# A change to a kernel

A Trainium2 kernel in raw Bass. Each change is traced through the code before it is run; then its result is given, and at the end why.

## The inputs

From the reference program:

~~~python
D_MODEL = 1024
BATCH = 1
SEQ = 256
DEPTH = 1
ATTN_HEADS = 8
HEAD_DIM = 64
ATTN_WIDTH = ATTN_HEADS * HEAD_DIM
Q_BLOCK = 128
POOL_WINDOWS = (2, 4, 8, 16)
POOL_GROUPS = len(POOL_WINDOWS)
POOL_WIDTH = D_MODEL - ATTN_WIDTH
POOL_GROUP_DIM = POOL_WIDTH // POOL_GROUPS
IN_WIDTH = 3 * ATTN_WIDTH + ATTN_HEADS + POOL_WIDTH
N_EXPERT_GROUPS = 4
EXPERTS_PER_GROUP = 8
TOP_K_EXPERT = 2
D_EXPERT = 256
N_MOD = 6
EPS = 1e-6
NEG_INF = -1e30
FGATE_BIAS_INIT = 3.0
CHUNK = 64
SB_HEADS = 8
SB_HEAD_DIM = 64
SB_WIDTH = SB_HEADS * SB_HEAD_DIM
HG_HEADS = 4
HG_HEAD_DIM = 128
HG_WIDTH = HG_HEADS * HG_HEAD_DIM
N_BRANCH = 2
D_FF = 4 * D_MODEL
IN_COLS = 3 * SB_WIDTH + 4 * HG_WIDTH + N_BRANCH * D_MODEL
_drawn_inputs = setup_inputs
def setup_inputs(seed=0):
    out = dict(first_inputs(seed))
    for name, value in second_inputs(seed + 1).items():
        if name != "x":
            out[name + "_2"] = value
    return out
def setup_inputs(seed=0):
    import zlib
    import numpy as np
    out = dict(_drawn_inputs(seed))
    spreads = {}
    factors = {'norm_mix_g': 6.121,
     'norm_ffn_g': 4.22,
     'b_fgate': 47.405,
     'b_router_group': 8.0,
     'b_router_expert': 8.0,
     'b_gate_2': 6.14,
     'lb_logits_2': 3.237,
     'hg_norm_g_2': 3.585}
    for name, (base, spread) in spreads.items():
        noise = np.random.default_rng([zlib.crc32(name.encode()), seed]).standard_normal(out[name].shape)
        drawn = base * np.exp(spread * noise) if base else spread * noise
        out[name] = __import__('jax').numpy.asarray(drawn.astype(out[name].dtype))
    for name, factor in factors.items():
        out[name] = (out[name] * factor).astype(out[name].dtype)
    return out
~~~

## The kernel

This version passes the check below. Parts that the changes do not touch are left out, as marked.

~~~python
import concourse.bass as bass
from concourse import mybir
from contextlib import ExitStack, contextmanager
import numpy as np
D = 1024
NE = 32
LIM = 32
MORE = 64
NR = 5
NS = 4
CONSTS = [("ident", 128), ("o32", 128), ("eps", 1), ("su", 128), ("ones", 128), ("neg", 256), ("maskA", 8),
          ("iota1", 64), ("desc", 8), ("ui", 128), ("negst", 128), ("hgm", 1024), ("reset", 256), ("st01", 128)]
NCONST = sum(n for _, n in CONSTS)
# ... lines 14 to 50 left out
        self.sem, self.n = sem, 0
# ... lines 52 to 56 left out
    def last(self):
        return self.sem, self.n
class Uncounted:
    def then_inc(self, sem, n):
        return self
# ... lines 62 to 75 left out
def flat(x):
    return x.rearrange("p a b -> p (a b)")
def build(nc, a, out):
    fp, fr, i32 = mybir.dt.float32, mybir.dt.float32r, mybir.dt.int32
    ACT, ALU, AX = mybir.ActivationFunctionType, mybir.AluOpType, mybir.AxisListType
    root = ExitStack()
    with root:
        def tensors(ctx):
            return lambda name, shape, dt=fp: ctx.enter_context(nc.sbuf_tensor(name, shape, dt))
        def sem(name):
            return root.enter_context(nc.semaphore(name))
        sb = tensors(root)
        psum = root.enter_context(nc.psum_tensor("psum", [128, 4096], fp))
        ps = [psum[:, 512 * i:512 * i + 512] for i in range(8)]
# ... lines 90 to 95 left out
        cst = sb("cst", [128, NCONST])
        C, o_ = {}, 0
# ... lines 98 to 100 left out
        X = sb("X", [128, 2, 1024])
        GT = sb("GT", [128, 2048])
        GTM, GTF = GT[:, 0:1024], GT[:, 1024:2048]
        both = ExitStack()
        XH = tensors(both)("XH", [128, 8, 256], fr)
        XL = tensors(both)("XL", [128, 8, 256], fr)
        both.close()
        overlay = ExitStack()
# ... lines 109 to 126 stand in the diff
        flag = sb("flag", [1, 1], i32)
        wgt = sb("wgt", [128, 2, 2])
        p1 = ExitStack()
        t1 = tensors(p1)
        xn = t1("xn", [128, 2, 1024])
        bfg = t1("bfg", [128, 8])
        wf = t1("wf", [128, 8, 8])
        psc = t1("psc", [128, 4])
# ... lines 135 to 139 left out
        bands = t1("bands", [128, 4, 384])
        pw = t1("pw", [128, 4, 128])
# ... lines 142 to 144 left out
        lf = t1("lf", [128, 2, 8])
        lt = t1("lt", [128, 2, 8])
# ... lines 147 to 158 stand in the diff
        OH = [t2(f"OH{i}", [128, 2, 32]) for i in range(2)]
# ... lines 160 to 166 left out
        RL = t2("RL", [128, 2, 36])
        ym = t2("ym", [128, 2, 1024])
        XNH = t2("XNH", [128, 2, 1024], fr)
# ... lines 170 to 177 stand in the diff
        ac = [XT[:, 6 + i, :] for i in range(2)]
# ... lines 179 to 185 stand in the diff
        XS = t2("XS", [128, 2, 64], fr)
        W1 = ym[:, 1, 0:128].rearrange("p (a b) -> p a b", a=2)
# ... lines 188 to 238 left out
        w_in, w_out = a["w_in_t"], a["w_out_t"]
        pieces = []
        def ada(b, k):
            return "ada", a["w_ada"], b, k
        def dense(w, b, k):
# ... lines 244 to 252 stand in the diff
            if y < NE // 4:
# ... lines 254 to 275 left out
        ring = [r[:, :] for r in raw]
        turns = [(E0 + k) % NR for k in range(NR)] + [NR + k + NS * h for k in range(NS) for h in range(2)] + [13, 14]
        slot, use, earlier, in_slot, last_exp = [], [], [], {}, {}
# ... lines 279 to 286 left out
            in_slot[k] = i
# ... lines 288 to 299 stand in the diff
        x_go = {n: sem(f"x_go_{n}") for n in ("pe", "act", "dve", "pool")}
        steps = []
        def counter(name):
            steps.append(Steps(sem(name)))
# ... lines 304 to 310 stand in the diff
        x_pe, x_act, x_dve = counter("x_pe"), counter("x_act"), counter("x_dve")
# ... lines 312 to 314 left out
        def at(name):
            if counting[0]:
                return Steps.count.get(name, (hi_made.sem, 1))
            return Steps.count[name]
        def landed(i):
            return raw_landed[slot[i]], 16 * use[i]
        def loaded(name):
            return small[name], 16
        cur = {}
        bank_of, holder = {}, {}
        class Banks:
            def __init__(self, ids):
                self.ids, self.k = ids, 0
            def take(self, e, name):
                k = self.ids[self.k % len(self.ids)]
                self.k += 1
                if k in holder:
                    e.wait_ge(*at(("read", holder[k])))
                holder[k] = name
                bank_of[name] = k
                return ps[k]
        def bank(name):
            return ps[bank_of.get(name, 0)]
        def mm(e, o, l, r, start, stop):
            return e.matmul(o, l, r, start=start, stop=stop, skip_group_check=True)
        def mm3(e, o, l, r, start, stop):
            mm(e, o, l[0], r[0], start, False)
            mm(e, o, l[0], r[1], False, False)
            return mm(e, o, l[1], r[0], False, stop)
        def turn(e, o, x, p=128):
            return e.transpose(o, x, C["ident"][0:p, 0:p])
        def b3(x, n):
            return x.rearrange("p (a b) -> p a b", b=1).broadcast_to([128, x.shape[1], n])
        def row2(x):
            return x.rearrange("p (a b) -> p a b", a=1).broadcast_to([128, 2, x.shape[1]])
        def sp_load(e, upto):
            while cur["sp"] < min(upto, NP):
                i = cur["sp"]
                cur["sp"] += 1
                kind, w, b, k = pieces[i]
                r = ring[slot[i]]
                if earlier[i] is not None:
                    e.wait_ge(*at(("freed", earlier[i])))
                if kind == "exp":
                    if slot[i] >= NR:
                        e.wait_ge(*at(("wread", 8 + (slot[i] - NR) % NS if slot[i] < NR + 2 * NS else 11)))
                    e.dma_start(r, w[b, :, 2048 * k:2048 * k + 2048]).then_inc(raw_landed[slot[i]], 16)
                else:
                    e.dma_start(r, w[b, k, :, :]).then_inc(raw_landed[slot[i]], 16)
        def sp_small(e, name, dst, src):
            e.dma_start(dst, src).then_inc(small[name], 16)
        def act_pieces(e, upto):
            while cur["act"] < upto:
                i = cur["act"]
                cur["act"] += 1
                kind, w, b, k = pieces[i]
                r = ring[slot[i]]
                if kind == "w":
                    j = split_no[i]
                    e.wait_ge(*landed(i))
                    if E1 <= i < E1 + NS:
                        e.wait_ge(*at(("freed", last_exp[NR + j % NS])))
# ... lines 377 to 397 stand in the diff
            e.wait_ge(*at(("hi", j)))
            if E1 <= i < E1 + NS:
                e.wait_ge(*at(("freed", last_exp[NR + NS + j % NS])))
            e.tensor_tensor(wlo[j % NS][:, :], ring[slot[i]], whi[j % NS][:, :], ALU.subtract).then_inc(
                *steps_(("lo", j), ("freed", i)))
        def pool_pieces(e, upto):
            while cur["pool"] < upto:
                i = cur["pool"]
                cur["pool"] += 1
                kind, w, b, k = pieces[i]
                r = ring[slot[i]]
# ... lines 409 to 428 stand in the diff
                cur["dve"] += 1
                kind, w, b, k = pieces[i]
                r = ring[slot[i]]
                if kind == "w" and not low_on_pool(i):
                    low_part(e, i, lo_dve)
# ... lines 434 to 446 stand in the diff
        def pe_rows(e, banks, b, k):
            i = ai[(b, k)]
            p = banks.take(e, ("ada_rows", b)) if k == 0 else bank(("ada_rows", b))
            e.wait_ge(*at("crep"))
            e.wait_ge(*landed(i))
            for c in range(4):
# ... lines 453 to 469 stand in the diff
            e.wait_ge(*steps_.last())
            e.activation(rs[:, t:t + 1], ss[:, t:t + 1], ACT.Ln, bias=C["eps"], scale=1.0 / D).then_inc(*steps_())
            e.wait_ge(*steps_.last())
            e.activation(rs[:, t:t + 1], rs[:, t:t + 1], ACT.Exp, scale=-0.5).then_inc(*steps_((name, "rs", t)))
        def dve_scale(e, t, dst, steps_, name):
            e.wait_ge(*at((name, "rs", t)))
            e.tensor_scalar(dst[:, t, :], X[:, t, :], rs[:, t:t + 1], None, ALU.mult).then_inc(*steps_((name, "xn", t)))
        def pe_turn(e, banks, src, q, steps_, name):
# ... lines 478 to 484 stand in the diff
        def dve_columns(e, acols, bcols, steps_, name, parts=True):
            for q in range(4):
                p = bank((name, q))
                e.wait_ge(*at((name, "turned", q)))
                for c in (2 * q, 2 * q + 1):
                    s = p[:, 256 * (c % 2):256 * (c % 2) + 256]
                    if bcols is None:
                        i = e.tensor_scalar(XT[:, c, :], s, acols[:, c:c + 1], None, ALU.mult)
                    else:
                        i = e.tensor_scalar(XT[:, c, :], s, acols[:, c:c + 1], bcols[:, c:c + 1], ALU.mult, ALU.add)
                    i.then_inc(*steps_(*[(name, "T", q), ("read", (name, q))] if c % 2 else []))
                if parts and q:
                    dve_low(e, q - 1, steps_, name)
            if parts:
                dve_low(e, 3, steps_, name)
# ... lines 500 to 502 left out
            e.tensor_tensor(XL[:, sl, :], XT[:, sl, :], XH[:, sl, :], ALU.subtract).then_inc(*steps_((name, "ready", q)))
        def act_high(e, steps_, name, qs=range(4)):
# ... lines 505 to 533 left out
        def feature_major(e, banks, j, xname, steps_, name, between=None):
# ... lines 535 to 549 left out
        def token_major(e, banks, j, xname, steps_, name, between=None):
# ... lines 551 to 572 left out
        def sp_mixer(e):
# ... lines 574 to 583 left out
            sp_small(e, "bands", bands[:, :, :].rearrange("p a b -> p (a b)"), a["bands"])
# ... lines 585 to 591 stand in the diff
            e.preload_act_table_set("natural_log_exp_and_others")
            e.wait_ge(*loaded("c"))
            e.activation(ce[:, :], cc[:, :], ACT.Exp, scale=-1.0).then_inc(*mix_act("ce"))
# ... lines 595 to 610 left out
            e.activation(lf[:, :, :], lt[:, :, :], ACT.Abs).then_inc(*mix_act())
            e.wait_ge(*mix_act.last())
# ... lines 613 to 649 stand in the diff
            if h >= 4:
                e.wait_ge(*at(("p_turned", h - 4)))
# ... lines 652 to 657 stand in the diff
        def act_pooled(e, g):
            e.wait_ge(*at(("mixed", g)))
            e.activation(XH[:, 4 + g, :], dT[:, g, :], ACT.Copy).then_inc(*mix_act(("catH", 4 + g)))
# ... lines 661 to 666 left out
        def dve_mixer(e):
# ... lines 668 to 673 left out
            e.tensor_tensor(cact[:, :], cc[:, :], ce[:, :], ALU.mult).then_inc(*mix_dve("cact"))
# ... lines 675 to 682 left out
                e.tensor_copy(flat(XT[:, 2 * q:2 * q + 2, :]), bank(("n1", q))[:, :]).then_inc(*mix_dve(("read", ("n1", q))))
# ... lines 684 to 689 left out
            e.tensor_copy(one[:, :], C["ident"]).then_inc(*mix_dve())
            e.wait_ge(*loaded("cst"))
            e.tensor_scalar(late[:, 0:128], C["neg"][:, 128:256], -1.0, None, ALU.mult).then_inc(*mix_dve())
            e.tensor_scalar(late[:, 128:384], C["neg"], -1.0, None, ALU.mult).then_inc(*mix_dve("late"))
            dve_ada(e, 1)
# ... lines 695 to 709 stand in the diff
            dve_pieces(e, 17)
# ... lines 711 to 714 left out
            e.tensor_copy(FF[:, :, 0:8], Fh[:, :, :]).then_inc(*mix_dve())
            e.tensor_tensor(FF[:, :, 8:16], pf, Fh[:, :, :], ALU.subtract).then_inc(*mix_dve(("read", "cum"), "FF"))
            p = bank("frow")
# ... lines 718 to 738 stand in the diff
            dve_scale_probs(e, 5)
            dve_scores(e, 6)
            dve_scores(e, 7)
            dve_cat(e, 0)
# ... lines 743 to 752 stand in the diff
            dve_probs(e, 6)
            dve_probs(e, 7)
# ... lines 755 to 771 stand in the diff
            e.wait_ge(*at(("mod", 2 + half)))
            e.wait_ge(*loaded("g"))
# ... lines 774 to 813 left out
        def pe_mixer(e):
# ... lines 815 to 836 left out
            e.wait_ge(*loaded("wf"))
            for t in range(2):
                for c in range(8):
# ... lines 840 to 845 stand in the diff
            for t in range(2):
# ... lines 847 to 854 left out
            e.wait_ge(*at("FF"))
# ... lines 856 to 883 stand in the diff
            pe_win(e, rest, 0)
# ... lines 885 to 915 stand in the diff
                for q in range(2):
# ... lines 917 to 919 left out
                e.wait_ge(*at("SEL"))
# ... lines 921 to 927 stand in the diff
                    i = mm(e, p[r][:, o:o + n_], qT[rows_, n, 128 * t:128 * t + 128], kT[rows_, n, 0:n_], False, t == 1)
            i.then_inc(*mix_pe(("scored", n)))
# ... lines 930 to 946 left out
        def pe_band(e, banks, g):
# ... lines 948 to 953 left out
            mm(e, p[:, 128:256], ut[:, 1, us], bands[:, g, 256:384], False, True).then_inc(*mix_pe(("band", g)))
        def pe_win(e, banks, g):
            p = banks.take(e, ("win", g))
# ... lines 957 to 994 stand in the diff
            e.activation(r2[4][:, :], r2[4][:, :], ACT.Exp).then_inc(*moe_act("ev_exp"))
# ... lines 996 to 1012 left out
        def act_gather(e, g, q):
# ... lines 1014 to 1017 left out
            for c in (2 * q, 2 * q + 1):
                e.activation(G[g % 2][:, c, :], p[:, 256 * (c % 2):256 * (c % 2) + 256], ACT.Identity, bias=BF[:, c:c + 1],
                             scale=AF[:, c:c + 1]).then_inc(*moe_act(*[("read", ("g", g, q)), ("G", g, q)] if c % 2 else []))
        def pool_moe(e):
            for n in X1:
# ... lines 1023 to 1045 stand in the diff
                if y:
# ... lines 1047 to 1060 left out
                if y:
# ... lines 1062 to 1068 stand in the diff
            step = rt_dve
            def first_max(src, n, mx_, hot):
# ... lines 1071 to 1075 left out
                e.tensor_tensor(hot[:, :, :], hot[:, :, :], row2(C["desc"][:, 8 - n:8]), ALU.mult).then_inc(*step())
                e.wait_ge(*step.last())
# ... lines 1078 to 1088 stand in the diff
            oh8 = r4[0][:, :, :].rearrange("p t g -> p (t g)").rearrange("p (a b) -> p a b", b=1).broadcast_to([128, 8, 8])
# ... lines 1090 to 1101 left out
            for i in range(2):
                for t in range(2):
                    e.tensor_tensor(OH[i][:, t, :].rearrange("p (g x) -> p g x", g=4), b3(r4[0][:, t, :], 8),
                                    r8[1 + 2 * i][:, t, :].rearrange("p (a b) -> p a b", a=1).broadcast_to([128, 4, 8]),
# ... lines 1106 to 1111 stand in the diff
            e.tensor_copy(CN[:, :], p[:, 64:96]).then_inc(*step(("read", "rank")))
# ... lines 1113 to 1118 left out
            e.tensor_tensor(r2[4][:, :], r2[2][:, :], r2[1][:, :], ALU.subtract).then_inc(*step("ev_diff"))
# ... lines 1120 to 1137 left out
        def dve_weights(e):
# ... lines 1139 to 1152 left out
            for i in range(2):
                e.tensor_tensor(OH[i][:, :, :], OH[i][:, :, :], b3(wgt[:, i, :], 32), ALU.mult).then_inc(*step())
# ... lines 1155 to 1176 stand in the diff
            mm(e, p[:, 32:64], C["ones"], MK[:, 0, :], True, False)
# ... lines 1178 to 1187 stand in the diff
                    p = pe_gate_up(e, ub.take(e, ("gu", y)), y, 0)
# ... lines 1189 to 1220 left out
        def pe_combine(e, y):
# ... lines 1222 to 1227 left out
            x.then_inc(*moe_pe(("combined", y)))
# ... lines 1229 to 1236 stand in the diff
                mm(e, o, XNH[:, 0, cs], SS[g % 2][:, 0, :], True, False)
# ... lines 1238 to 1634 left out
            e.tensor_scalar(NON, C["ones"], -1.0, None, ALU.mult).then_inc(*hyb_dve("non"))
# ... lines 1636 to 1690 left out
                    e.tensor_tensor(X[:, t, cs], X[:, t, cs], bank(("w_out", t, b))[:, :], ALU.add).then_inc(
                        *hyb_dve(("read", ("w_out", t, b)), ("x3", t, b)))
# ... lines 1693 to 1980 left out
    w_in = x["w_in"][0]
# ... lines 1982 to 1985 left out
    data = {
        "x": x["x"],
        "c_t": cols(x["c"][0]),
        "consts": const_table(),
        "bands": band_table(),
        "g_cols": _np.stack([cols(x["norm_mix_g"][0]), cols(x["norm_ffn_g"][0]),
# ... lines 1992 to 2027 left out
~~~

## The check

Each version is built for the chip and then run in the instruction-level simulator with its race detector on. The run must end, and the outputs must be finite and agree with the reference within bounds. A version can fail by a data race, a semaphore race, a deadlock, NaN or inf, wrong values, a read of memory that it has not written, or a refusal by the build. The simulator fills memory that was never written with NaN and refuses most reads of bytes that still belong to an earlier tile.

## Change 1, to the kernel above

~~~diff
--- before.py
+++ after.py
@@ -109,18 +109,16 @@
         XWG = tensors(overlay)("XWG", [128, 4096])
         overlay.close()
         raw += [sb(f"raw{NR + 2 * NS + i}", [128, 2048]) for i in range(2)]
-        rows = ExitStack()
-        SEL = tensors(rows)("SEL", [16, 8, 128], fr)
-        rows.close()
         XT = sb("XT", [128, 8, 256])
         cc = sb("cc", [128, 8])
         ce = sb("ce", [128, 8])
         cact = sb("cact", [128, 8])
         gcol = sb("gcol", [128, 4, 8])
         badc = sb("badc", [128, 48])
-        mcol = sb("mcol", [128, 4, 8])
+        mcol = sb("mcol", [128, 5, 8])
         acol = sb("acol", [128, 2, 8])
         ss = sb("ss", [128, 2])
+        ss2 = sb("ss2", [128, 2])
         rs = sb("rs", [128, 2])
         rq = sb("rq", [128, 2])
         sq2 = sb("sq2", [128, 2])
@@ -147,12 +145,15 @@
         Fh = t1("Fh", [128, 2, 8], fr)
         FF = t1("FF", [128, 2, 16])
         FR = t1("FR", [16, 384], fr)
+        SEL = t1("SEL", [16, 8], fr)
         one = t1("one", [128, 128], fr)
         late = t1("late", [128, 384], fr)
         mxs = t1("mxs", [128, 8, 2])
         sms = t1("sms", [128, 8, 2])
-        acc = [t1(f"acc{i}", [128, 512]) for i in range(2)] + [flat(XT[:, 4 + 2 * i:6 + 2 * i, :]) for i in range(2)]
+        acc = [t1(f"acc{i}", [128, 512]) for i in range(2)] + [flat(XT[:, 2 * i:2 * i + 2, :]) for i in range(2)]
         p1.close()
+        WR, WS = [GTM[:, 288 * i:288 * i + 288].rearrange("p (a b) -> p a b", a=8) for i in range(2)]
+        RB, RS = GTM[:, 576:612], GTM[:, 612:648]
         p2 = ExitStack()
         t2 = tensors(p2)
         big = t2("big", [128, 2, 32])
@@ -170,8 +171,6 @@
         XNL = t2("XNL", [128, 2, 1024], fr)
         p2a = ExitStack()
         t2a = tensors(p2a)
-        WR = t2a("WR", [128, 8, 36])
-        RB = t2a("RB", [128, 36])
         G = [t2a(f"G{i}", [128, 8, 256]) for i in range(2)]
         aT = [XT[:, i, :] for i in range(2)]
         sa = [XT[:, 4 + i, :] for i in range(2)]
@@ -179,7 +178,7 @@
         SS = [t2a(f"SS{i}", [128, 2, 256], fr) for i in range(2)]
         SW = t2a("SW", [128, 2, 256])
         WT = [t2a(f"WT{i}", [128, 256]) for i in range(2)]
-        AF, BF = acol[:, 1, :], mcol[:, 2, :]
+        AF, BF = acol[:, 1, :], mcol[:, 3, :]
         lg, le = RL[:, :, 0:4], RL[:, :, 4:36]
         p2a.close()
         XWD = raw[NR + 2 * NS - 1]
@@ -244,9 +243,9 @@
             return "w", w, b, k
         pieces += [ada(0, 0), ada(0, 1), ada(2, 0), dense(w_in, 0, 0), ada(2, 1), dense(w_in, 1, 0), dense(w_in, 2, 0)]
         pieces += [ada(1, 0), ada(1, 1), ada(3, 0), dense(w_in, 0, 1), ada(3, 1), dense(w_in, 1, 1)]
-        pieces += [ada(4, 0), dense(w_in, 2, 1), ada(4, 1), dense(w_in, 3, 0), ada(5, 0), dense(w_in, 3, 1), ada(5, 1), ada(6, 0)]
-        pieces += [dense(w_out, 0, 1), ada(6, 1), dense(w_out, 1, 1), ada(7, 0), dense(w_out, 0, 0), ada(7, 1), dense(w_out, 1, 0)]
-        pieces += [ada(b, k) for b in range(8, 12) for k in range(2)]
+        pieces += [dense(w_in, 2, 1), ada(4, 0), dense(w_in, 3, 0), ada(4, 1), dense(w_in, 3, 1), ada(5, 0), ada(5, 1)]
+        pieces += [dense(w_out, 0, 1), ada(6, 0), dense(w_out, 1, 1), ada(6, 1), ada(7, 0), ada(7, 1), ada(8, 0), ada(8, 1)]
+        pieces += [dense(w_out, 0, 0), ada(9, 0), dense(w_out, 1, 0), ada(9, 1)] + [ada(b, k) for b in (10, 11) for k in range(2)]
         ai = {(pieces[i][2], pieces[i][3]): i for i in range(len(pieces)) if pieces[i][0] == "ada"}
         E0 = len(pieces)
         for y in range(NE // 4 + 1):
@@ -288,12 +287,12 @@
         def low_on_pool(i):
             j = split_no[i]
             if i < E0:
-                return j >= 10
+                return j >= 8
             if i < E1 + 20:
                 return i in (E1, E1 + 1, E1 + 4)
             return j % 3 == 0
         raw_landed = [sem(f"raw_landed{i}") for i in range(len(ring))]
-        small = {n: sem(f"ld_{n}") for n in ("c", "first", "cst", "later", "badc", "g", "x", "wf", "bfg", "bands", "pw", "psc", "gtm", "gtf",
+        small = {n: sem(f"ld_{n}") for n in ("c", "first", "cst", "later", "badc", "g", "x", "wf", "bfg", "bands", "pw", "psc", "gtf",
                                              "fin", "wr", "rb", "lb", "bg", "hng", "fg")}
         out_stored = [sem(f"out_stored{i}") for i in range(2)]
         x_landed, x_met = sem("x_landed"), sem("x_met")
@@ -304,7 +303,7 @@
             return steps[-1]
         hi_made = counter("hi_made")
         lo_dve, lo_pool = counter("lo_dve"), counter("lo_pool")
-        ada_pe, ada_act, ada_pool = counter("ada_pe"), counter("ada_act"), counter("ada_pool")
+        ada_pe, ada_act = counter("ada_pe"), counter("ada_act")
         mix_pe, mix_act, mix_dve = counter("mix_pe"), counter("mix_act"), counter("mix_dve")
         moe_pe, moe_act, moe_dve = counter("moe_pe"), counter("moe_act"), counter("moe_dve")
         rt_dve = counter("rt_dve")
@@ -377,21 +376,11 @@
                     elif j >= NS:
                         e.wait_ge(*at(("wread", j - NS)))
                     e.activation(whi[j % NS][:, :], r, ACT.Copy).then_inc(*hi_made(("hi", j)))
-                elif kind == "ada" and b in range(4, 8):
-                    e.wait_ge(*landed(i))
-                    for c in range(4):
-                        x = r[:, 512 * c:512 * c + 512]
-                        e.activation(x, x, ACT.Copy, scale=cact[:, 4 * k + c:4 * k + c + 1]).then_inc(*ada_act(("scaled", i, c)))
         def act_ada(e, b):
-            s = acc[b // 2 % 2 if b < 4 else b % 2 + 2]
+            s = acc[b // 2 % 2 if b < 4 else b % 2 + 2 * (b >= 10)]
             e.wait_ge(*at(("ada_rows", b)))
-            if b == 8:
-                e.wait_ge(*at("flog_sum"))
-                e.wait_ge(*at(("n1", "ready", 3)))
-            if b in (1, 3):
-                e.wait_ge(*at(("accread", b - 1)))
-            if b >= 10:
-                e.wait_ge(*at(("accread", b - 2)))
+            if b not in (0, 2):
+                e.wait_ge(*at(("accread", b - 1 if b < 4 else (1, 3)[b % 2] if b < 6 else b - 2)))
             e.activation(s[:, :], bank(("ada_rows", b))[:, :], ACT.Copy).then_inc(*ada_act(("read", ("ada_rows", b)), ("acc", b)))
         def low_part(e, i, steps_):
             j = split_no[i]
@@ -409,20 +398,6 @@
                 if kind == "w":
                     if low_on_pool(i):
                         low_part(e, i, lo_pool)
-                elif kind == "ada" and b in range(4, 8):
-                    pool_ada(e, i, b, k)
-        def pool_ada(e, i, b, k):
-            s, r = acc[b % 2], ring[slot[i]]
-            if k == 0:
-                e.wait_ge(*at(("accread", (1, 3, 4, 5)[b - 4])))
-            e.wait_ge(*at(("scaled", i, 3)))
-            for c in range(4):
-                if k == 0 and c == 0:
-                    continue
-                if k or c > 1:
-                    e.wait_ge(*ada_pool.last())
-                e.tensor_tensor(s[:, :], r[:, 0:512] if c == 1 and not k else s[:, :], r[:, 512 * c:512 * c + 512], ALU.add).then_inc(
-                    *ada_pool(*[("freed", i)] if c == 3 else [], *[("acc", b)] if c == 3 and k else []))
         def dve_pieces(e, upto):
             while cur["dve"] < upto:
                 i = cur["dve"]
@@ -434,13 +409,12 @@
         def dve_ada(e, b):
             p = bank(("ada", b))
             e.wait_ge(*at(("ada_sum", b)))
-            if b in (4, 5, 10, 11):
-                d = (GTM if b < 6 else GTF)[:, 512 * (b % 2):512 * (b % 2) + 512]
-                e.wait_ge(*loaded("gtm" if b < 6 else "gtf"))
+            if b >= 10:
+                d = GTF[:, 512 * (b % 2):512 * (b % 2) + 512]
+                e.wait_ge(*loaded("gtf"))
                 e.tensor_tensor(d, d, p[:, :], ALU.add).then_inc(*mix_dve(("read", ("ada", b)), ("mod", b)))
             else:
-                v = b // 2 if b < 4 else b // 2 - 1
-                d = mcol[:, v, 4 * (b % 2):4 * (b % 2) + 4]
+                d = mcol[:, b // 2, 4 * (b % 2):4 * (b % 2) + 4]
                 e.wait_ge(*loaded("badc"))
                 e.tensor_tensor(d, p[:, 0:4], badc[:, 4 * b:4 * b + 4], ALU.add).then_inc(
                     *mix_dve(("read", ("ada", b)), ("mod", b)))
@@ -453,17 +427,16 @@
                 x = mm(e, p[32 * c:32 * c + 32, :], crep[:, 4 * k + c, :], ring[slot[i]][:, 512 * c:512 * c + 512], k == 0, k == 1)
             x.then_inc(*ada_pe(("freed", i), *[("ada_rows", b)] if k else []))
         def pe_ada(e, banks, b):
-            s = acc[b // 2 % 2 if b < 4 else b % 2 if b < 8 else b % 2 + 2]
-            one32 = C["ones"] if b in range(4, 8) else C["o32"]
+            s = acc[b // 2 % 2 if b < 4 else b % 2 + 2 * (b >= 10)]
             p = banks.take(e, ("ada", b))
             e.wait_ge(*at(("acc", b)))
-            e.wait_ge(*loaded("cst" if b in range(4, 8) else "first"))
-            if b in (4, 5, 10, 11):
-                mm(e, p[:, :], one32, s[:, :], True, True).then_inc(*mix_pe(("ada_sum", b), ("accread", b)))
+            e.wait_ge(*loaded("first"))
+            if b >= 10:
+                mm(e, p[:, :], C["o32"], s[:, :], True, True).then_inc(*mix_pe(("ada_sum", b), ("accread", b)))
             else:
                 for q in range(3):
-                    mm(e, p[:, q:q + 1], s[:, 128 * q:128 * q + 128], one32[:, 0:1], q == 0, False)
-                mm(e, p[:, 3:4], s[:, 384:512], one32[:, 0:1], False, True).then_inc(*mix_pe(("ada_sum", b), ("accread", b)))
+                    mm(e, p[:, q:q + 1], s[:, 128 * q:128 * q + 128], C["o32"][:, 0:1], q == 0, False)
+                mm(e, p[:, 3:4], s[:, 384:512], C["o32"][:, 0:1], False, True).then_inc(*mix_pe(("ada_sum", b), ("accread", b)))
         def act_stat(e, t, ready, steps_, name):
             e.wait_ge(*ready)
             e.activation(flat(XT[:, 4 * t:4 * t + 4, :]), X[:, t, :], ACT.Square, accum_out=ss[:, t:t + 1]).then_inc(*steps_())
@@ -478,7 +451,7 @@
             p = banks.take(e, (name, q))
             for c in (2 * q, 2 * q + 1):
                 for t in range(2):
-                    if c == 0:
+                    if c == 0 and name != "x0":
                         e.wait_ge(*at((name, "xn", t)))
                     i = turn(e, p[:, 256 * (c % 2) + 128 * t:256 * (c % 2) + 128 * t + 128], src[:, t, 128 * c:128 * c + 128])
             i.then_inc(*steps_((name, "turned", q)))
@@ -585,7 +558,8 @@
             sp_small(e, "pw", pw[:, :, :], a["w_pool_t"])
             sp_small(e, "psc", psc[:, :], a["pool_scale_cols"])
             sp_small(e, "later", cst[:, NSOON:], a["consts"][:, NSOON:])
-            sp_small(e, "gtm", GTM, a["b_ada"][0:1, 2048:3072].broadcast_to([128, 1024]))
+            sp_small(e, "wr", WR, a["w_router"])
+            sp_small(e, "rb", RB, a["b_router"][0:1, :].broadcast_to([128, 36]))
             sp_small(e, "gtf", GTF, a["b_ada"][0:1, 5120:6144].broadcast_to([128, 1024]))
             sp_load(e, E0 + NR)
         def act_mixer(e):
@@ -613,37 +587,45 @@
             e.activation(lf[:, :, :], lf[:, :, :], ACT.Exp, scale=-1.0).then_inc(*mix_act())
             e.wait_ge(*mix_act.last())
             e.activation(lf[:, :, :], lf[:, :, :], ACT.Ln, bias=1.0).then_inc(*mix_act("lf_log"))
-            act_pieces(e, 17)
+            act_pieces(e, 18)
             act_copy(e, kT, 1.0, mix_act, "k")
-            act_pieces(e, 19)
+            act_ada(e, 4)
+            act_pieces(e, 21)
             act_rows(e, vt, 0, mix_act, "v")
+            act_ada(e, 5)
             act_soft(e, 0)
             act_soft(e, 1)
             act_rows(e, vt, 1, mix_act, "v")
-            act_pieces(e, 20)
             act_soft(e, 2)
             act_soft(e, 3)
-            act_pieces(e, 22)
+            act_pieces(e, 23)
+            act_ada(e, 6)
             act_rows(e, ut, 0, mix_act, "u")
             act_soft(e, 4)
             act_soft(e, 5)
-            act_pieces(e, 23)
+            act_xt(e, (0, 1))
+            act_ada(e, 7)
+            act_xt(e, (2, 3))
             act_rows(e, ut, 1, mix_act, "u")
             act_heads(e, 0)
             act_soft(e, 6)
             act_soft(e, 7)
             act_heads(e, 1)
-            for g in range(4):
+            for g in range(2):
                 act_band(e, g)
-            act_pieces(e, 25)
+            act_ada(e, 8)
+            for g in range(2, 4):
+                act_band(e, g)
+            act_pieces(e, 29)
             act_heads(e, 2)
-            for g in range(4):
+            for g in range(2):
                 act_pooled(e, g)
-            act_pieces(e, 26)
+            act_ada(e, 9)
+            for g in range(2, 4):
+                act_pooled(e, g)
+            act_pieces(e, 31)
             act_heads(e, 3)
-            act_pieces(e, 28)
-            for b in range(8, 12):
-                act_ada(e, b)
+            act_pieces(e, E0)
         def act_soft(e, h):
             p = bank(("sc", h))
             e.wait_ge(*at(("mx", h)))
@@ -652,6 +634,13 @@
             for t, n, o in ((0, 128, 0), (1, 256, 128)):
                 e.activation(Sp[h % 4][:, o:o + n], p[:, o:o + n], ACT.Exp, bias=mxs[:, h, t:t + 1], scale=-1.0,
                              accum_out=sms[:, h, t:t + 1]).then_inc(*mix_act(*[("soft", h), ("read", ("sc", h))] if t else []))
+        def act_xt(e, qs):
+            for q in qs:
+                e.wait_ge(*at(("x0", "turned", q)))
+                if q == 0:
+                    e.wait_ge(*at("flog_sum"))
+                e.activation(flat(XT[:, 2 * q:2 * q + 2, :]), bank(("x0", q))[:, :], ACT.Copy).then_inc(
+                    *mix_act(("read", ("x0", q)), ("x0", "T", q)))
         def act_band(e, g):
             e.wait_ge(*at(("band", g)))
             e.activation(dT[:, g, :], bank(("band", g))[:, 0:256], ACT.Copy).then_inc(*mix_act(("read", ("band", g)), ("dT", g)))
@@ -695,15 +684,14 @@
             dve_pieces(e, 11)
             dve_ada(e, 3)
             dve_half(e, 1)
-            dve_pieces(e, 15)
+            dve_pieces(e, 14)
             p = bank("flog")
             e.wait_ge(*at("flog_sum"))
             e.wait_ge(*loaded("bfg"))
             e.tensor_tensor(lt[:, :, :], p[:, 0:16].rearrange("p (a b) -> p a b", a=2), row2(bfg[:, :]), ALU.add).then_inc(
                 *mix_dve(("read", "flog"), "lt"))
             e.wait_ge(*at(("n1", "H", 3)))
-            e.tensor_copy(SEL[:, :, :], C["maskA"][0:16, :].rearrange("p (a b) -> p a b", b=1).broadcast_to([16, 8, 128])).then_inc(
-                *mix_dve("SEL"))
+            e.tensor_copy(SEL[:, :], C["maskA"][0:16, :]).then_inc(*mix_dve("SEL"))
             e.wait_ge(*at("lf_log"))
             e.scalar_tensor_tensor(out=lf[:, :, :], in0=lt[:, :, :], scalar=0.0, in1=lf[:, :, :],
                                    op0=ALU.min, op1=ALU.subtract).then_inc(*mix_dve("lf"))
@@ -718,21 +706,21 @@
             e.wait_ge(*at("f_turned"))
             e.tensor_copy(FR[:, 0:128], p[0:16, 0:128]).then_inc(*mix_dve())
             e.tensor_copy(FR[:, 128:384], p[0:16, 0:256]).then_inc(*mix_dve(("read", "frow"), "FR"))
-            dve_pieces(e, 19)
+            dve_pieces(e, 18)
             dve_scores(e, 0)
             dve_scores(e, 1)
             dve_scale_probs(e, 0)
             dve_scale_probs(e, 1)
             dve_scores(e, 2)
             dve_scores(e, 3)
+            dve_ada(e, 4)
             dve_probs(e, 0)
             dve_probs(e, 1)
             dve_scale_probs(e, 2)
             dve_scale_probs(e, 3)
-            dve_ada(e, 4)
-            dve_pieces(e, 22)
             dve_scores(e, 4)
             dve_scores(e, 5)
+            dve_ada(e, 5)
             dve_probs(e, 2)
             dve_probs(e, 3)
             dve_scale_probs(e, 4)
@@ -743,10 +731,10 @@
             dve_scale_probs(e, 6)
             dve_scale_probs(e, 7)
             dve_cat(e, 1)
-            dve_ada(e, 5)
+            dve_ada(e, 6)
             dve_probs(e, 4)
             dve_probs(e, 5)
-            dve_pieces(e, 24)
+            dve_ada(e, 7)
             dve_cat(e, 2)
             for g in range(2):
                 dve_pooled(e, g)
@@ -755,17 +743,23 @@
             for g in range(2, 4):
                 dve_pooled(e, g)
             dve_cat(e, 3)
-            dve_pieces(e, E0)
-            for b in (8, 9, 10, 6, 7, 11):
-                dve_ada(e, b)
-            for t in range(2):
-                for b in range(2):
-                    cs = slice(512 * b, 512 * b + 512)
-                    d, p = xn[:, t, cs], ps[2 * b + t]
-                    e.wait_ge(*at(("mix_sum", t, b)))
-                    e.tensor_tensor(d, p[:, :], GTM[:, cs], ALU.mult).then_inc(*mix_dve(("read", ("mixed_out", t, b))))
-                    e.wait_ge(*mix_dve.last())
-                    e.tensor_tensor(X[:, t, cs], X[:, t, cs], d, ALU.add).then_inc(*mix_dve(("x1", t, b)))
+            dve_ada(e, 8)
+            dve_ada(e, 9)
+            e.wait_ge(*mix_dve.last())
+            e.scalar_tensor_tensor(out=AF, in0=mcol[:, 4, :], scalar=1.0, in1=gcol[:, 1, :], op0=ALU.add, op1=ALU.mult).then_inc(
+                *mix_dve("AF"))
+            e.wait_ge(*mix_dve.last())
+            e.wait_ge(*loaded("wr"))
+            e.tensor_tensor(WS, WR, b3(AF, 36), ALU.mult).then_inc(*mix_dve("WS"))
+            e.wait_ge(*at("shifted"))
+            e.wait_ge(*loaded("rb"))
+            e.tensor_tensor(RS, bank("shift")[:, 0:36], RB, ALU.add).then_inc(*mix_dve(("read", "shift"), "RS"))
+            for n in range(8):
+                e.wait_ge(*at(("mix_sum", n)))
+                e.wait_ge(*at(("x0", "T", n // 2)))
+                e.scalar_tensor_tensor(out=XT[:, n, :], in0=ps[n % 4][:, 256 * (n // 4):256 * (n // 4) + 256],
+                                       scalar=mcol[:, 2, n:n + 1], in1=XT[:, n, :], op0=ALU.mult, op1=ALU.add).then_inc(
+                    *mix_dve(("x1", n), ("read", ("x1", n))))
         def dve_half(e, half):
             s = slice(4 * half, 4 * half + 4)
             e.wait_ge(*at(("mod", half)))
@@ -840,6 +834,7 @@
                     i = mm(e, p[:, 8 * t:8 * t + 8], XT[:, c, 128 * t:128 * t + 128], wf[:, c, :], c == 0, c == 7)
             i.then_inc(*mix_pe("flog_sum"))
             feature_half(e, kb, 4, 1, "k")
+            pe_block(e, ab, 4)
             p = ab.take(e, "cum")
             e.wait_ge(*at("lf"))
             e.wait_ge(*loaded("cst"))
@@ -856,28 +851,38 @@
             for t in range(2):
                 i = turn(e, p[0:16, 128 * t:128 * t + 128], FF[:, t, :])
             i.then_inc(*mix_pe("f_turned"))
+            pe_block(e, ab, 5)
             pe_scores(e, qb, 0)
             token_half(e, vb, 5, 1, "v", 1)
             pe_scores(e, kb, 1)
+            pe_ada(e, ab, 4)
             token_half(e, ab, 6, 0, "u", 0)
             pe_probs(e, vb, 0)
             pe_probs(e, vb, 1)
-            pe_ada(e, vb, 4)
+            pe_block(e, vb, 6)
             token_half(e, ab, 7, 1, "u", 0)
             pe_scores(e, qb, 2)
+            pe_ada(e, vb, 5)
+            pe_turn(e, vb, X, 0, mix_pe, "x0")
+            pe_turn(e, vb, X, 1, mix_pe, "x0")
             token_half(e, ab, 6, 0, "u", 1)
             pe_probs(e, vb, 2)
             pe_probs(e, vb, 3)
+            pe_block(e, vb, 7)
+            pe_turn(e, vb, X, 2, mix_pe, "x0")
+            pe_turn(e, vb, X, 3, mix_pe, "x0")
             token_half(e, ab, 7, 1, "u", 1)
             pe_scores(e, kb, 3)
             rest = Banks([4, 5, 6, 7])
             pe_values(e, rest, 0)
             pe_values(e, rest, 1)
-            pe_ada(e, rest, 5)
+            pe_ada(e, rest, 6)
             pe_band(e, rest, 0)
             pe_band(e, rest, 1)
             pe_probs(e, rest, 4)
             pe_probs(e, rest, 5)
+            pe_block(e, rest, 8)
+            pe_ada(e, rest, 7)
             pe_band(e, rest, 2)
             pe_band(e, rest, 3)
             pe_values(e, rest, 2)
@@ -885,31 +890,44 @@
             pe_win(e, rest, 1)
             pe_probs(e, rest, 6)
             pe_probs(e, rest, 7)
+            pe_block(e, rest, 9)
             pe_win(e, rest, 2)
             pe_win(e, rest, 3)
             pe_values(e, rest, 3)
-            pe_rows(e, rest, 8, 0)
-            pe_rows(e, rest, 8, 1)
-            pe_rows(e, rest, 9, 0)
-            pe_rows(e, rest, 9, 1)
             pe_ada(e, rest, 8)
-            for b in range(2):
-                for t in range(2):
-                    pe_mix_part(e, b, t, 1, 8 + b, range(4))
-                pe_rows(e, rest, 10 + b, 0)
-                pe_rows(e, rest, 10 + b, 1)
-                pe_ada(e, rest, 9 + b)
-            pe_ada(e, rest, 6)
-            pe_ada(e, rest, 7)
-            pe_ada(e, rest, 11)
-            for b in range(2):
-                for t in range(2):
-                    pe_mix_part(e, b, t, 0, 10 + b, range(3))
-            for t in range(2):
-                for b in range(2):
-                    pe_mix_part(e, b, t, 0, 10 + b, range(3, 4)).then_inc(
-                        *mix_pe(("mix_sum", t, b), *[("wread", 10 + b)] if t else []))
-                    holder[2 * b + t] = ("mixed_out", t, b)
+            for n in range(4):
+                pe_mix_part(e, n, 1)
+            pe_ada(e, rest, 9)
+            for n in range(4, 8):
+                pe_mix_part(e, n, 1)
+            p = rest.take(e, "shift")
+            e.wait_ge(*at(("mod", 7)))
+            e.wait_ge(*loaded("wr"))
+            for c in range(8):
+                i = mm(e, p[:, 0:36], BF[:, c:c + 1].broadcast_to([128, 128]), WR[:, c, :], c == 0, c == 7)
+            i.then_inc(*mix_pe("shifted"))
+            for n in range(8):
+                pe_mix_part(e, n, 0)
+                if n == 6:
+                    for c in range(4):
+                        pe_logits(e, c)
+                if n == 7:
+                    pe_logits(e, 4)
+                if n >= 2:
+                    pe_back(e, n - 2)
+            pe_logits(e, 5)
+            pe_logits(e, 6)
+            pe_back(e, 6)
+            pe_back(e, 7)
+            pe_logits(e, 7)
+            for k in range(1, 4):
+                holder[k] = ("x1", 4 + k)
+            few = Banks([1, 2])
+            for b in (10, 11):
+                pe_block(e, few, b)
+        def pe_block(e, banks, b):
+            for k in range(2):
+                pe_rows(e, banks, b, k)
         def pe_scores(e, banks, n):
             p = [banks.take(e, ("sc", 2 * n + r)) for r in range(2)]
             if n == 0:
@@ -921,7 +939,7 @@
                 e.wait_ge(*at("FR"))
             for r in range(2):
                 mm(e, p[r][:, 0:384], one[:, :], late[:, :], True, False)
-                mm(e, p[r][:, 0:384], SEL[:, 2 * n + r, :], FR[:, :], False, False)
+                mm(e, p[r][:, 0:384], SEL[:, 2 * n + r:2 * n + r + 1].broadcast_to([16, 128]), FR[:, :], False, False)
             for t, n_, o in ((0, 128, 0), (1, 256, 128)):
                 for r in range(2):
                     rows_ = slice(64 * r, 64 * r + 64)
@@ -957,38 +975,68 @@
             e.wait_ge(*at(("dT", g)))
             e.wait_ge(*loaded("pw"))
             mm(e, p[:, 0:256], pw[:, g, :], dT[:, g, :], True, True).then_inc(*mix_pe(("win_sum", g)))
-        def pe_mix_part(e, b, t, kb, j, cs):
+        def pe_mix_part(e, n, kb):
+            b, j = n // 4, (10, 8)[kb] + n // 4
             e.wait_ge(*at(("lo", j)))
             h, l = whi[j % NS], wlo[j % NS]
-            x = slice(128 * t, 128 * t + 128)
-            k = 2 * b + t
+            k = n % 4
             if kb and k in holder:
                 e.wait_ge(*at(("read", holder[k])))
-            for c in cs:
+            if not kb and b:
+                e.wait_ge(*at(("x1", k)))
+            for c in range(4):
                 e.wait_ge(*at(("cat", 4 * kb + c)))
-                w = slice(512 * c, 512 * c + 512)
-                i = mm3(e, ps[k][:, :], (XH[:, 4 * kb + c, x], XL[:, 4 * kb + c, x]), (h[:, w], l[:, w]),
-                        kb == 1 and c == 0, kb == 0 and c == 3)
-            return i.then_inc(*mix_pe(("wread", j))) if kb and t else i
-        X1 = [("x1", t, b) for t in range(2) for b in range(2)] + [("wread", 11)]
+                w = slice(512 * c + 128 * k, 512 * c + 128 * k + 128)
+                i = mm3(e, ps[k][:, 256 * b:256 * b + 256], (h[:, w], l[:, w]), (XH[:, 4 * kb + c, :], XL[:, 4 * kb + c, :]),
+                        kb == 1 and c == 0 and b == 0, kb == 0 and c == 3)
+            i.then_inc(*mix_pe(*[("mix_sum", n)] if not kb else [], *[("wread", j)] if k == 3 else []))
+        def pe_back(e, n):
+            e.wait_ge(*at(("x1", n)))
+            for t in range(2):
+                k = 4 + 2 * t + n // 4
+                if n % 4 == 0:
+                    if k in holder:
+                        e.wait_ge(*at(("read", holder[k])))
+                    holder[k] = ("acc", t)
+                i = mm(e, ps[k][:, 128 * (n % 4):128 * (n % 4) + 128], XT[:, n, 128 * t:128 * t + 128], C["ident"], n % 4 == 0, False)
+            i.then_inc(*mix_pe(("back", n)))
+        def pe_logits(e, n):
+            if n == 0:
+                e.wait_ge(*at(("x1", 4)))
+                e.wait_ge(*at("WS"))
+                holder[0] = "route"
+                bank_of["route"] = 0
+            e.wait_ge(*at(("x1", n)))
+            for t in range(2):
+                i = mm(e, bank("route")[:, 36 * t:36 * t + 36], XT[:, n, 128 * t:128 * t + 128], WS[:, n, :], n + t == 0, n == 7)
+            i.then_inc(*mix_pe(("routed", n)))
+        X1 = [("routed", 7), ("x1", 7)]
         NQ = NE // 4
         xi = {(pieces[i][2], pieces[i][3]): i for i in range(E0, E1)}
         def sp_moe(e):
             for n in X1:
                 e.wait_ge(*at(n))
-            sp_small(e, "wr", WR[:, :, :], a["w_router"])
-            sp_small(e, "rb", RB[:, :], a["b_router"][0:1, :].broadcast_to([128, 36]))
+            sp_load(e, E0 + 15)
+            e.wait_ge(*at("mask"))
             sp_small(e, "fin", GTM, a["norm_final_g"].rearrange("(a n) -> a n", a=1).broadcast_to([128, 1024]))
             sp_load(e, E1 + NR)
         def act_moe(e):
-            for t in range(2):
-                e.wait_ge(*at(("scored", 3) if t == 0 else ("accread", 11)))
-                act_stat(e, t, at(("x1", t, 1)), moe_act, "n2")
-            for n in X1:
-                e.wait_ge(*at(n))
-            for t in range(2):
-                e.wait_ge(*at(("n2", "xn", t)))
-            e.activation(XNH[:, :, :], ym[:, :, :], ACT.Copy).then_inc(*moe_act("xnh"))
+            for h in range(2):
+                e.wait_ge(*at(("back", 4 * h + 3)))
+                for t in range(2):
+                    e.activation(flat(G[0][:, 4 * t + 2 * h:4 * t + 2 * h + 2, :]), ps[4 + 2 * t + h][:, :], ACT.Square,
+                                 accum_out=(ss, ss2)[h][:, t:t + 1]).then_inc(*moe_act(("n2sq", h)))
+            e.wait_ge(*at("ss"))
+            e.activation(rs[:, :], ss[:, :], ACT.Ln, bias=C["eps"], scale=1.0 / D).then_inc(*moe_act())
+            e.wait_ge(*moe_act.last())
+            e.activation(rs[:, :], rs[:, :], ACT.Exp, scale=-0.5).then_inc(*moe_act("n2rs"))
+            e.wait_ge(*moe_act.last())
+            for t in range(2):
+                for h in range(2):
+                    e.activation(XNH[:, t, 512 * h:512 * h + 512], ps[4 + 2 * t + h][:, :], ACT.Copy, scale=rs[:, t:t + 1]).then_inc(
+                        *moe_act(("xnh", 2 * t + h)))
+            act_ada(e, 10)
+            act_ada(e, 11)
             e.wait_ge(*at("lg_less"))
             e.activation(r4[1][:, :, :], r4[1][:, :, :], ACT.Exp).then_inc(*moe_act("lg_exp"))
             e.wait_ge(*at("ev_diff"))
@@ -1023,23 +1071,15 @@
                 e.wait_ge(*at(n))
             pool_pieces(e, E1 + 2)
         def dve_moe(e):
-            e.wait_ge(*at(("mod", 8)))
-            e.wait_ge(*at(("mod", 9)))
-            e.tensor_scalar(acol[:, 1, :], mcol[:, 3, :], 1.0, None, ALU.add).then_inc(*rt_dve())
-            e.wait_ge(*rt_dve.last())
-            e.tensor_tensor(acol[:, 1, :], acol[:, 1, :], gcol[:, 1, :], ALU.mult).then_inc(*rt_dve("AF"))
-            for t in range(2):
-                e.wait_ge(*at(("x1", t, 1)))
-                dve_scale(e, t, ym, rt_dve, "n2")
-            e.wait_ge(*rt_dve.last())
-            dve_columns(e, AF, BF, rt_dve, "n2", parts=False)
-            e.wait_ge(*at("xnh"))
-            e.tensor_tensor(XNL[:, :, :], ym[:, :, :], XNH[:, :, :], ALU.subtract).then_inc(*rt_dve("xnl"))
+            e.wait_ge(*at(("n2sq", 1)))
+            e.tensor_tensor(ss[:, :], ss[:, :], ss2[:, :], ALU.add).then_inc(*rt_dve("ss"))
             dve_route(e)
             dve_pick(e, 0)
             dve_pick(e, 1)
             dve_weights(e)
             dve_spread(e, 0)
+            dve_ada(e, 10)
+            dve_ada(e, 11)
             for y in range(NQ + 1):
                 if y and y % 2 == 0 and y // 2 + 1 < NE // 8:
                     dve_pick(e, y // 2 + 1)
@@ -1062,7 +1102,7 @@
                     for n in range(2):
                         cs = slice(512 * n, 512 * n + 512)
                         e.wait_ge(*at(("down", y - 1, n)))
-                        e.wait_ge(*at(("combined", y - 3) if y >= 3 else "xnl"))
+                        e.wait_ge(*at(("combined", y - 3) if y >= 3 else ("xnl", 3)))
                         e.tensor_tensor(ym[:, (y - 1) % 2, cs], bank(("d", y - 1, n))[:, :], GTF[:, cs], ALU.mult).then_inc(
                             *moe_dve(("read", ("d", y - 1, n)), ("y", y - 1, n)))
         def dve_route(e):
@@ -1078,11 +1118,12 @@
                 e.tensor_reduce(r2[5][:, :], hot[:, :, :], AX.X, ALU.max).then_inc(*step())
                 e.wait_ge(*step.last())
                 e.tensor_tensor(hot[:, :, :], hot[:, :, :], b3(r2[5][:, :], n), ALU.is_equal).then_inc(*step())
-            e.wait_ge(*at("routed"))
-            e.wait_ge(*loaded("rb"))
             e.wait_ge(*loaded("later"))
-            e.tensor_tensor(RL[:, :, :], bank("route")[:, 0:72].rearrange("p (a b) -> p a b", a=2), row2(RB[:, :]), ALU.add).then_inc(
-                *step(("read", "route")))
+            e.wait_ge(*at("n2rs"))
+            e.wait_ge(*at(("routed", 7)))
+            for t in range(2):
+                e.scalar_tensor_tensor(out=RL[:, t, :], in0=bank("route")[:, 36 * t:36 * t + 36], scalar=rs[:, t:t + 1], in1=RS,
+                                       op0=ALU.mult, op1=ALU.add).then_inc(*step(*[("read", "route")] if t else []))
             first_max(lg, 4, r2[0], r4[0])
             e.tensor_tensor(r4[1][:, :, :], lg, b3(r2[0][:, :], 4), ALU.subtract).then_inc(*step("lg_less"))
             b4 = big[:, :, :].rearrange("p t (g x) -> p (t g) x", g=4)
@@ -1106,6 +1147,12 @@
                                     ALU.mult).then_inc(*step())
             e.wait_ge(*step.last())
             e.tensor_tensor(MK[:, :, :], OH[0][:, :, :], OH[1][:, :, :], ALU.add).then_inc(*step("mask"))
+            for t in range(2):
+                for h in range(2):
+                    cs = slice(512 * h, 512 * h + 512)
+                    e.wait_ge(*at(("xnh", 2 * t + h)))
+                    e.scalar_tensor_tensor(out=XNL[:, t, cs], in0=ps[4 + 2 * t + h][:, :], scalar=rs[:, t:t + 1], in1=XNH[:, t, cs],
+                                           op0=ALU.mult, op1=ALU.subtract).then_inc(*step(("xnl", 2 * t + h)))
             p = bank("rank")
             e.wait_ge(*at("ranked"))
             e.tensor_copy(RK[:, :, :], p[:, 0:64].rearrange("p (a b) -> p a b", a=2)).then_inc(*step())
@@ -1155,22 +1202,6 @@
             e.wait_ge(*step.last())
             e.tensor_tensor(OH[0][:, :, :], OH[0][:, :, :], OH[1][:, :, :], ALU.add).then_inc(*step("weights"))
         def pe_moe(e, banks):
-            for q in range(4):
-                pe_turn(e, banks, ym, q, moe_pe, "n2")
-            p = banks.take(e, "route")
-            e.wait_ge(*loaded("wr"))
-            for c in range(8):
-                e.wait_ge(*at(("n2", "T", c // 2)))
-                for t in range(2):
-                    i = mm(e, p[:, 36 * t:36 * t + 36], XT[:, c, 128 * t:128 * t + 128], WR[:, c, :], c + t == 0, c == 7)
-            i.then_inc(*moe_pe("routed"))
-            for k in range(4, 8):
-                if k in holder:
-                    e.wait_ge(*at(("read", holder[k])))
-            for t in range(2):
-                for n in range(2):
-                    mm(e, ps[4 + 2 * t + n], C["ident"], X[:, t, 512 * n:512 * n + 512], True, False)
-                    holder[4 + 2 * t + n] = ("acc", t)
             p = Banks([0]).take(e, "rank")
             e.wait_ge(*at("mask"))
             mm(e, p[:, 0:32], C["su"], MK[:, 0, :], True, True)
@@ -1178,10 +1209,12 @@
             mm(e, p[:, 32:64], C["su"], MK[:, 1, :], False, True)
             mm(e, p[:, 64:96], C["ones"], MK[:, 0, :], True, False)
             mm(e, p[:, 64:96], C["ones"], MK[:, 1, :], False, True).then_inc(*moe_pe("ranked"))
-            e.wait_ge(*at("ev_diff"))
             gb, ub, db, tb = Banks([0, 2]), Banks([1]), Banks([2, 0]), Banks([3])
             for q in range(4):
                 pe_gather(e, gb, 0, q)
+                if q == 1:
+                    pe_ada(e, Banks([3]), 10)
+                    pe_ada(e, Banks([1]), 11)
             gb = db
             for y in range(NQ + 1):
                 if y < NQ:
@@ -1229,8 +1262,9 @@
         def pe_gather(e, gb, g, q):
             p = gb.take(e, ("g", g, q))
             e.wait_ge(*at(("picked", g)))
-            e.wait_ge(*at("xnh"))
-            e.wait_ge(*at("xnl"))
+            if g == 0 and q == 0:
+                e.wait_ge(*at(("xnh", 3)))
+                e.wait_ge(*at(("xnl", 3)))
             for c in (2 * q, 2 * q + 1):
                 o = p[:, 256 * (c % 2):256 * (c % 2) + 256]
                 cs = slice(128 * c, 128 * c + 128)
~~~

### Trace

1. The hunks, in order.
- Allocation: SEL leaves the "rows" overlay and becomes a [16, 8] tile in p1. mcol grows to 5 rows and ss2 appears. acc[2] and acc[3] move to XT chunks 0-1 and 2-3.
- GTM now holds WR, WS, RB and RS. AF/BF stay at acol[:, 1] and move to mcol[:, 3].
- Piece order changes, with ada blocks 4-9 now going through PE. low_on_pool starts at j >= 8. The pool_ada path and its semaphore go.
- x is transposed (banks "x0") and copied to XT by ACT. The mixer output is feature-major: x1 in XT, banks 0-3 in 256-column halves.
- Logits come from unnormalised XT with WS; the shift goes in RS. pe_back fills banks 4-7. RMS sums use ss/ss2 with a dump in G[0].
- Ada 10 and 11 move after the mixer; "fin" waits for the mask.

2. Piece list. The new counts are 7+6+7+8+4+4 = 36, so E0 is unchanged. Split numbers: w_in (2,1) is j5 at index 13, j6 at 15, j7 at 17, j8 at 20, j9 at 22, j10 at 28, j11 at 30. `j = (10, 8)[kb] + n // 4` picks j8/j9 for kb=1 and j10/j11 for kb=0, matching the pieces.

3. Does `dve_pieces(e, 14)`, placed before "lt", hang on hi j5? Before the change j5 sat at index 14, and `dve_pieces(e, 15)` in the same place already needed it, while the printed `act_pieces(e, 17)` comes after lf_log. The ACT call that supplied it lies in left-out lines and must have reached 15; it now covers index 13 too.

4. Ring of five slots, if slots go round by index. Piece 16 needs freed 11, 17 needs 12 (lo j4), 18 needs 13 (lo j5), 19 needs 14 (block 4). Block 5 comes after block 4 on PE. Piece 20 needs freed 15 (lo j6), given by `dve_pieces(e, 17)`, which runs before FR; PE's f_turned precedes block 5. Piece 25 needs lo j8 on Pool, piece 33 lo j10. Each is produced by an instruction that does not wait on the later piece.

5. whi reuse. hi j8 waits wread 4, given by feature_half k, which precedes block 4. hi j9 waits wread 5, given by token_half v 1, and `act_pieces(e, 23)` follows rows v 1. hi j10 and j11 wait on wread 6 and 7, the u halves. No loop.

6. Bank cycles. Suppose ab and vb have two banks each (their ids are left out). frow would wait for act_ada(4). ACT reaches it after pieces to 17 and the kT copy, neither needing frow. On vb, x0_0 would wait for ada_rows 6; act_ada(6) needs soft 2 and 3, whose scores PE has issued. probs 2 would wait for act_xt(0), after soft 4 and 5; `pe_scores(e, qb, 2)` is earlier. On rest, values 2 takes bank 7 after ada_rows 8, and act_ada(8) needs, among others, bands 0 and 1 and accread 6, which PE issues earlier. Nothing circular.

7. acc waits. b=4 uses acc[0] after accread 1, b=5 acc[1] after accread 3, b=6 to 9 wait b-2. Right, since b=0,1 shared acc[0] and b=2,3 acc[1].

8. XT overwrite by act_xt. It waits for flog_sum only; the old wait on ("n1", "ready", 3) is gone. Does DVE's dve_low still read XT? PE's x0 transposes follow matmuls that use XL of both halves, so "turned" implies those subtractions, provided the left-out halves wait for them. ACT's own XT reads are covered by the same chain: dve_low waits for ("n1", "H", q), so "turned" implies those copies too.

9. Mixer sum. start is true only for kb=1, c=0, b=0; it clears the bank's bits, so the 256-511 half overwrites first and accumulates after, as the Trainium skill's PSUM page states. PE writing n=4 in bank 0 while DVE reads n=0 there is held by `if not kb and b: e.wait_ge(*at(("x1", k)))`. The gate mcol[:, 2] comes from ada 4 and 5 through `b // 2`; AF uses row 4 (b=8,9) and BF row 3 (b=6,7).

10. Operands. The x1 update has one PSUM input, an SBUF scalar and an SBUF in1. RL likewise: PSUM, rs, RS. XNL: PSUM, rs, XNH. The stationary step-0 broadcasts of BF and SEL are new; the Trainium skill's fast-weight-load range for the column step includes 0 and it names no ban. This is a residual risk.

11. Router algebra: RL = rs·(x1·AF·W) + (BF·W + rb), the same as before. WS waits AF through mix_dve.last(). RS reaches RL through x1 counts on the same semaphore and then routed 7.

12. Bank 0 for route: logits wait x1 4, the last DVE read there. pe_back: banks 4+2t+n//4, start at n%4 == 0, each waiting its holder. ACT squares banks 4 and 6 after back 3 while PE writes 5 and 7. DVE's XNL follows xnh of the same bank, and ACT has then moved to the next bank. Combine comes after gathers that waited xnl 3 and xnh 3.

13. G[0] dump over p1 memory: back 3 follows x1 3, after every pooled and cat step and after PE's ada 8 and 9. p1 is finished apart from crep, which pe_rows still reads for ada 10 and 11 and which lies outside G[0].

14. acc[2] over XT: act_ada(10) waits ada_rows 10, issued after routed 7 and back 7; PE matmuls complete in order. The reading pe_ada 10 sits in gather 0, before gate-up. Banks 3 and 1 hold ("ada", 10) and ("ada", 11), so tb and ub takes wait for DVE's GTF updates, which orders the GTF read behind "down".

15. "fin" over GTM: it waits "mask", after RL read RS and after PE's logits. sp_load(E0 + 15) before it waits wread 8 to 11, the last being the final kb=0 part, which also ends the XH/XL reads. The removed `ev_diff` wait on PE is covered by picked 0, issued after ev_diff on DVE.

16. Left out: any other use of old names such as ("x1", t, b), and the bank ids. In the printed lines every such use is replaced. Space grows by 40 bytes of permanent tiles and 32 in p1, while p2a shrinks.

17. Weighing: no printed line leaves an access unordered or a wait unmet. The riskiest new access is act_ada(10) overwriting XT, closed by `e.wait_ge(*at(("ada_rows", b)))`. The forecast is a pass, with leftover risk in the stationary broadcasts and unseen lines.

Verdict before the run: it passes the check (chance of passing: 75 in 100).

### Result

The version passed the check.

## Why change 1 passed

A near version read memory that it had not written, or went out of bounds:

~~~text
RuntimeError: Attempt to read data for sbuf tensor acc0 (id: 77) accessed memory that's potentially conflicting with
  - SW (line 84, 
~~~

From that version to this one:

~~~diff
--- before.py
+++ after.py
@@ -151,5 +151,5 @@
         mxs = t1("mxs", [128, 8, 2])
         sms = t1("sms", [128, 8, 2])
-        acc = [t1(f"acc{i}", [128, 512]) for i in range(2)]
+        acc = [t1(f"acc{i}", [128, 512]) for i in range(2)] + [flat(XT[:, 2 * i:2 * i + 2, :]) for i in range(2)]
         p1.close()
         WR, WS = [GTM[:, 288 * i:288 * i + 288].rearrange("p (a b) -> p a b", a=8) for i in range(2)]
@@ -378,5 +378,5 @@
                     e.activation(whi[j % NS][:, :], r, ACT.Copy).then_inc(*hi_made(("hi", j)))
         def act_ada(e, b):
-            s = acc[b // 2 % 2 if b < 4 else b % 2]
+            s = acc[b // 2 % 2 if b < 4 else b % 2 + 2 * (b >= 10)]
             e.wait_ge(*at(("ada_rows", b)))
             if b not in (0, 2):
@@ -428,5 +428,5 @@
             x.then_inc(*ada_pe(("freed", i), *[("ada_rows", b)] if k else []))
         def pe_ada(e, banks, b):
-            s = acc[b // 2 % 2 if b < 4 else b % 2]
+            s = acc[b // 2 % 2 if b < 4 else b % 2 + 2 * (b >= 10)]
             p = banks.take(e, ("ada", b))
             e.wait_ge(*at(("acc", b)))
~~~

The change moves ada blocks 10 and 11 behind the mixer, while acc[0] and acc[1] are p1 tiles. By then `p1.close()` has freed their bytes for later tiles; the message names `SW`, a p2a tile, on those of acc0. The passing version keeps the late blocks off those bytes. `acc` gains two views, `flat(XT[:, 2 * i:2 * i + 2, :])`, and both users choose them by `b % 2 + 2 * (b >= 10)`, so act_ada(10) writes acc[2] and act_ada(11) acc[3] in permanent XT. XT is free then: ("ada_rows", 10) comes on PE after routed 7 and back 7, and pe_ada 10 and 11 read in gather 0, before gate-up.

The near version lacks those views and uses `b % 2`, so block 10 lands in acc0. Its message refuses a read of acc0 as conflicting with SW, a p2a tile. The reading instruction is cut from the message; likely it is pe_ada's matmul of block 10. The deciding rule is the check's: most reads of bytes that still belong to another tile are refused, this read of acc0 among them. It is stated with the check and shown by the message.

The trace in hindsight. The forecast was right. Step 14 comes nearest: it puts acc[2] on XT and orders the overwrite and the read. It never asks why blocks 10 and 11 may not stay in acc[0] and acc[1], so the p1 lifetime, the real danger, goes unnamed; step 13 says p1 is finished but does not tie that to acc. Step 8 is false in "It waits for flog_sum only": act_xt also waits `("x0", "turned", q)` for each q, and flog_sum only at q == 0; the step itself relies on turned. Step 1 is wrong in part in "ada blocks 4-9 now going through PE": the removed lines already send blocks 8 and 9 through `pe_rows`, so only 4-7 leave the ACT and Pool path. Recounted and right: 36 pieces, j5 at 13, j8 at 20, j10 at 28, 40 and 32 bytes. Steps 3, 6 and 8 rested on left-out lines or guessed bank counts. The pass settles the build's acceptance of the stationary broadcasts; their behaviour on the chip is not run.

To carry over. When a change delays the use of a scratch tile past the close of its overlay, check which later tiles own those bytes at the new time, and that writer and reader both pick the replacement buffer.
